# A change to a kernel

A Trainium2 kernel in raw Bass. Each change is traced through the code before it is run; then its result is given, and at the end why.

## The inputs

From the reference program:

~~~python
D_MODEL = 1024
BATCH = 1
SEQ = 1024
DEPTH = 1
D_PLE = 256
D_MIX = D_MODEL
ATTN_HEADS = 8
HEAD_DIM = 64
D_ATTN = ATTN_HEADS * HEAD_DIM
POOL_WINDOWS = (2, 4, 8, 16)
POOL_GROUPS = len(POOL_WINDOWS)
D_POOL = D_MIX - D_ATTN
POOL_CH = D_POOL // POOL_GROUPS
D_IN = 3 * D_ATTN + ATTN_HEADS + D_POOL
D_FF = int(math.ceil(8 * D_MODEL / 3 / 256) * 256)
Q_BLOCK = 128
RMS_EPS = 1e-6
DEPTH_2 = 2
CHUNK = 64
MEM_LEN = 256
MEM_HEADS = 4
MEM_W = MEM_HEADS * HEAD_DIM
MIX_W = D_MODEL
BR_W = MIX_W - MEM_W
A_HEADS = BR_W // HEAD_DIM
B_HEADS = BR_W // (2 * HEAD_DIM)
LORA_W = 64
LORA_A = 64
N_A = DEPTH_2 // 2
N_B = DEPTH_2 - N_A
A_SHIFT = 3 * BR_W + LORA_W + LORA_A
A_IN = A_SHIFT + BR_W + 2 * MEM_W
B_IN = 2 * BR_W + 2 * MEM_W
NORM_EPS = 1e-6
LNX_EPS = 64e-5
_drawn_inputs = setup_inputs
def setup_inputs(seed=0):
    out = dict(first_inputs(seed))
    for name, value in second_inputs(seed + 1).items():
        if name != "x":
            out[name + "_2"] = value
    return out
def setup_inputs(seed=0):
    import zlib
    import numpy as np
    out = dict(_drawn_inputs(seed))
    spreads = {}
    factors = {'mem_norm_2': 8.0,
     'a_w2_2': 8.398,
     'a_lnx_b_2': 13.529,
     'b_lam_k1_2': 4.654,
     'b_subln_2': 15.966,
     'a_a0_2': 6.11,
     'a_k_k_2': 6.032,
     'a_k_a_2': 4.831,
     'a_lnx_w_2': 4.992,
     'kv_norm_2': 3.589}
    for name, (base, spread) in spreads.items():
        noise = np.random.default_rng([zlib.crc32(name.encode()), seed]).standard_normal(out[name].shape)
        drawn = base * np.exp(spread * noise) if base else spread * noise
        out[name] = __import__('jax').numpy.asarray(drawn.astype(out[name].dtype))
    for name, factor in factors.items():
        out[name] = (out[name] * factor).astype(out[name].dtype)
    return out
~~~

## The kernel

This version passes the check below. Parts that the changes do not touch are left out, as marked.

~~~python
import itertools
import math
from contextlib import ExitStack
import numpy as np
import concourse.bass as bass
import concourse.mybir as mybir
F32 = mybir.dt.float32
F32R = mybir.dt.float32r
F16 = mybir.dt.float16
I32 = mybir.dt.int32
ALU = mybir.AluOpType
ACT = mybir.ActivationFunctionType
AX = mybir.AxisListType
P = 128
D = 1024
S = 1024
KT = D // P
ST = S // P
HALF = 512
EPS = 1e-6
NEG = -1.0e30
LN_SET, LN_EXP_SET = 5, 6
HD = 64
ATT_H = 8
ATT_W = ATT_H * HD
POOL_G = 4
LEAD = 16
# ... lines 28 to 31 left out
MEM_W = 256
BR = 768
BT = BR // P
LORA = 64
LNX_EPS = 64e-5
CH = 64
NCH = S // CH
# ... lines 39 to 45 stand in the diff
    ("a_lnx_w_2", 6), ("a_lnx_b_2", 6), ("kv_norm_2", 8), ("b_subln_2", 1),
]
class Signal:
    def __init__(self, sem, table, first):
        self.sem, self.table, self.first, self.n = sem, table, first, 0
    def up(self, event, by=1):
        self.n += by
        assert not self.first or event not in self.table, event
        self.table[event] = self.n
        return self.sem, by
    def at(self, event):
        if self.first:
            return self.sem, self.table.get(event, 1)
        return self.sem, self.table[event]
# ... lines 60 to 70 left out
    def __init__(self, shared, name):
        self.shared, self.name = shared, name
    def up(self, event, by=1):
        return self.shared.up((self.name, event), by)
    def at(self, event):
        return self.shared.at((self.name, event))
class Signals:
    def __init__(self, nc, ctx, known):
        self.nc, self.ctx, self.known, self.by_name = nc, ctx, known, {}
        self.first = "built" not in known
# ... lines 81 to 93 left out
class Kernel:
    X, XH, XL, RING = 0, 8192, 16384, 24576
    SLOTS, SLOT = 4, 2048
    CONST = RING + SLOTS * SLOT
    F = CONST + 2432
    COLS = 53200
    R = F + 15360
    def __init__(self, nc, ctx, A, out, known):
        self.nc, self.A, self.out = nc, A, out
        self.s = Signals(nc, ctx, known)
        self.base = (nc.sbuf_base + 63) // 64 * 64
        self.pieces = {}
# ... lines 106 to 108 left out
        self.ring = tuple(self.RING + j * self.SLOT for j in range(self.SLOTS))
# ... lines 110 to 114 left out
        self.col = self.CONST
        self.ident, self.ones, self.block64 = self.const(P), self.const(P), self.const(P)
        self.n_vec = sum(n for _, n in VEC_ROWS)
        self.vecs = self.const(self.n_vec)
        self.vec, at = {}, 0
# ... lines 120 to 123 left out
        self.rtok, self.carry = self.const(ST, 4), self.const(32)
        self.tok, self.neg_half = self.const(4, ST, 8), self.const(1)
        self.low = self.const(CH)
        self.up_col = self.col
        self.up, self.upi, self.eye = self.const(CH), self.const(CH), self.const(CH)
# ... lines 129 to 134 left out
        self.hi, self.lo = self.tiles(self.XH), self.tiles(self.XL)
# ... lines 136 to 154 left out
        if (col, n) not in self.pieces:
# ... lines 156 to 177 left out
class Step:
    weights = ()
    fills_ring = prepares = False
    paces, slots = True, 0
    def __init__(self, k):
        self.k, self.s, self.id = k, k.s, k.new_id()
    def plan(self):
        pass
    def sp(self, sp):
        pass
    def pe(self, pe):
        pass
    def act(self, act):
        pass
    def dve(self, dve):
        pass
    def pool(self, pool):
        pass
class Prepare(Step):
    prepares = True
    def __init__(self, k, one=False):
        super().__init__(k)
        self.one = one
class Ring(Step):
    def __init__(self, k, slots):
        super().__init__(k)
        self.slots = tuple(slots)
# ... lines 205 to 237 left out
    def __init__(self, k, **events):
        super().__init__(k)
        self.events = events
# ... lines 241 to 243 left out
    def sp(self, sp):
        self.wait(sp, "sp")
    def pe(self, pe):
        self.wait(pe, "pe")
    def act(self, act):
        self.wait(act, "act")
    def dve(self, dve):
        self.wait(dve, "dve")
    def pool(self, pool):
        self.wait(pool, "pool")
class Squares:
    def __init__(self, k, col, n):
        self.bufs, self.n = [k.at(col + j * HALF, HALF) for j in range(n)], 0
        self.had = [None] * n
    def turn(self, event):
        j = self.n % len(self.bufs)
        self.n += 1
        was, self.had[j] = self.had[j], event
        return self.bufs[j], was
# ... lines 263 to 287 stand in the diff
        pool.memset(k.eps, EPS)
        pool.memset(k.neg_half, -0.5)
        pool.memset(k.ident, 0.0).then_inc(*s.made.up("ident0"))
        pool.wait_ge(*s.made.at("ident0"))
        pool.affine_select(k.ident, k.ident, [[-1, P]], ALU.not_equal, 1.0, base=0,
                           channel_multiplier=1).then_inc(*s.made.up("ident"))
# ... lines 294 to 299 stand in the diff
        self.rows = begin.rows
    def pe(self, pe):
        k, s, ps = self.k, self.s, self.k.ps
        name, n = VEC_ROWS[-1]
        pe.wait_ge(*s.dma_vec.at((name, 0)))
        pe.transpose(ps[:, 3, 0:P], self.rows[:, 0, :], k.ident)
        pe.transpose(ps[:, 3, P:2 * P], self.rows[:, 1, :], k.ident).then_inc(*s.turn.up("vecs"))
        k.free[3] = ("step_dve", "vecs")
    def dve(self, dve):
        k, s, ps = self.k, self.s, self.k.ps
        dve.wait_ge(*s.turn.at("vecs"))
        dve.tensor_copy(k.vecs, ps[:, 3, 0:k.n_vec]).then_inc(*s.step_dve.up("vecs"))
    def pool(self, pool):
        pool.wait_ge(*self.s.step_dve.at("vecs"))
class Constants(Step):
    def __init__(self, k):
        super().__init__(k)
        at = k.R
# ... lines 318 to 323 left out
    def pool(self, pool):
        k, s = self.k, self.s
        for h in range(2):
            pool.iota(self.ri[64 * h:64 * h + 64], [[0, CH]], base=0, channel_multiplier=1).then_inc(*s.made.up(("row", h)))
            pool.wait_ge(*s.made.at(("row", h)))
        pool.iota(self.ci, [[1, CH]], base=0, channel_multiplier=0).then_inc(*s.made.up("iota"))
# ... lines 330 to 334 left out
        pool.memset(self.keep, 1.0).then_inc(*s.made.up("sets"))
        pool.wait_ge(*s.made.at("sets"))
        for h in range(2):
            o = 64 * h
            pool.memset(k.block64[o:o + 64, o:o + 64], 1.0 / 64).then_inc(*s.made.up(("block", h)))
            pool.wait_ge(*s.made.at(("block", h)))
            for p in range(BT):
                pool.memset(k.sel[o:o + 64, p, 2 * p + h:2 * p + h + 1], 1.0).then_inc(*s.made.up(("sel", h, p)))
                pool.wait_ge(*s.made.at(("sel", h, p)))
        pool.affine_select(self.keep[0:12], self.keep[0:12], [[1, BR]], ALU.is_ge, 0.0, base=0,
                           channel_multiplier=-64).then_inc(*s.made.up("keep"))
        pool.wait_ge(*s.made.at("keep"))
        pool.affine_select(k.selt[0:12], self.keep[0:12], [[-1, BR]], ALU.is_ge, 0.0, base=63,
                           channel_multiplier=64).then_inc(*s.made.up("all"))
        pool.wait_ge(*s.made.at("all"))
    def dve(self, dve):
        k, s = self.k, self.s
        dve.wait_ge(*s.made.at("iota"))
# ... lines 353 to 365 left out
            ins = dve.tensor_copy(self.sf[j], self.si[j])
        ins.then_inc(*s.step_dve.up("levels"))
        dve.wait_ge(*s.step_dve.at("levels"))
# ... lines 369 to 379 stand in the diff
        self.hi, self.lo, self.ready, self.by, self.waited = hi, lo, ready, by, set()
    def wait(self, pe, s, q, first):
        h = first // self.by
        if (q, h) not in self.waited:
            self.waited.add((q, h))
            for name, event in self.ready(q, h):
                pe.wait_ge(*s[name].at(event))
class RowNorm(Step):
    def __init__(self, k, i, row, dma, junk, hi, lo, col, n_cols=D):
        super().__init__(k)
        self.i, self.row, self.dma, self.junk, self.hi, self.lo = i, row, dma, junk, hi, lo
        self.n = n_cols // P
        self.ss, self.r = col[:, 0:1], col[:, 1:2]
        self.bank, self.scaled = 4 + 2 * (i % 2), ("row_scaled", self.id)
    def act(self, act):
        k, s = self.k, self.s
        act.wait_ge(*s[self.dma[0]].at(self.dma[1]))
        act.activation(self.junk, self.row, ACT.Square, accum_out=self.ss).then_inc(*s.row_sq.up(self.id))
        act.wait_ge(*s.row_sq.at(self.id))
        k.functions(act, LN_EXP_SET)
        act.activation(self.r, self.ss, ACT.Ln, bias=k.eps, scale=1.0 / D).then_inc(*s.step_act.up((self.id, "ln")))
        act.wait_ge(*s.step_act.at((self.id, "ln")))
        act.activation(self.r, self.r, ACT.Exp, scale=-0.5).then_inc(*s.row_r.up(self.id))
    def dve(self, dve):
# ... lines 404 to 409 stand in the diff
        self.row = row
    def pe(self, pe):
        k, s, row = self.k, self.s, self.row
        pe.wait_ge(*s.made.at("ident"))
# ... lines 414 to 418 left out
        ins.then_inc(*s.turn.up(row.id))
        k.free[row.bank] = k.free[row.bank + 1] = ("lo_of_x_dve", row.id)
class SplitRow(Step):
    def __init__(self, k, row):
        super().__init__(k)
        self.row = row
    def turned(self):
        return self.k.banks(self.row.bank).rearrange("p (a b) -> p a b", a=self.row.n)
    def act(self, act):
        s, row = self.s, self.row
        act.wait_ge(*s.turn.at(row.id))
        act.copy(row.hi, self.turned()).then_inc(*s.hi_of_x.up(row.id))
    def dve(self, dve):
        s, row = self.s, self.row
        dve.wait_ge(*s.hi_of_x.at(row.id))
        dve.tensor_tensor(row.lo, self.turned(), row.hi.bitcast(F32), ALU.subtract).then_inc(*s.lo_of_x_dve.up(row.id))
class OutRows:
    def __init__(self, k, stat, y, gain, gain_event, hn, row_hi, row_lo, x_events, y_free=None):
        self.k, self.s, self.id, self.stat, self.gain, self.gain_event, self.hn = k, k.s, k.new_id(), k.tok[:, stat], gain, gain_event, hn
        self.y, self.x_events = y, x_events
        self.y_free = y_free or (lambda j: [("row_added", (self.id, j - 4))] if j > 3 else [])
        self.rows = [NormedRow(k, self, j, row_hi, row_lo) for j in range(ST)] if hn else None
# ... lines 441 to 444 left out
class RowSum(Step):
    def __init__(self, k, of, j):
        super().__init__(k)
        self.of, self.j, self.stat = of, j, of.stat[:, j]
    def dve(self, dve):
        s, of, j, stat = self.s, self.of, self.j, self.stat
        dve.wait_ge(*s.row_sq.at((of.id, j, 1)))
        dve.scalar_tensor_tensor(stat[:, 2:3], stat[:, 0:1], D * EPS, stat[:, 1:2], ALU.add, ALU.add).then_inc(*s.row_sum.up((of.id, j)))
    def pool(self, pool):
        s, of, j, stat = self.s, self.of, self.j, self.stat
        pool.wait_ge(*s.row_sum.at((of.id, j)))
        pool.tensor_tensor(stat[:, 3:4], stat[:, 2:3], self.k.neg_half, ALU.pow).then_inc(*s.row_pow.up((of.id, j)))
class RowAdd(Step):
    def __init__(self, k, of, j, events):
        super().__init__(k)
        self.of, self.j, self.events = of, j, events
    def dve(self, dve):
        k, s, of, j = self.k, self.s, self.of, self.j
# ... lines 463 to 469 left out
class RowSquare(Step):
    def __init__(self, k, of, j, events):
        super().__init__(k)
        self.of, self.j, self.events, self.row = of, j, events, of.rows[j]
    def act(self, act):
        k, s, of, j = self.k, self.s, self.of, self.j
# ... lines 476 to 479 left out
    def pool(self, pool):
        k, s, of, j = self.k, self.s, self.of, self.j
        ms, mean, r = (of.stat[:, j, c:c + 1] for c in (4, 5, 6))
# ... lines 483 to 488 left out
class NormedRow:
    def __init__(self, k, of, j, row_hi, row_lo):
        tok = slice(j * P, (j + 1) * P)
        self.id, self.n, self.bank = k.new_id(), KT, 4 + 2 * (j % 2)
        self.row, self.scaled = of.hn(j), ("row_normed", (of.id, j))
        self.hi, self.lo = row_hi[:, :, tok], row_lo[:, :, tok]
class FfnRow(Step):
    def __init__(self, k, of, j, p, junk):
        super().__init__(k)
        self.of, self.j, self.p, self.junk, self.stat = of, j, p, junk, of.stat[:, j]
    def act(self, act):
        s, of, j = self.s, self.of, self.j
# ... lines 501 to 503 left out
        act.activation(self.junk, of.y(j), ACT.Square, accum_out=self.stat[:, 0:1]).then_inc(*s.row_sq.up((of.id, j, 0)))
    def pool(self, pool):
        k, s, of, j, stat = self.k, self.s, self.of, self.j, self.stat
# ... lines 507 to 516 left out
def row_plan(k, of, j, keep=(), added=(), squared=()):
    steps = [RowAdd(k, of, j, added)]
# ... lines 519 to 521 left out
def out_plan(k, of, keep=lambda j: ()):
    plan = {}
    turned = lambda j: [("turn", of.rows[j - 2].id)] if of.rows and j > 1 else []
# ... lines 525 to 531 left out
def row_gain(k, n, at, row, events=()):
    return Dma(k, k.at(at, D), row.partition_broadcast(P), f"dma_gain{n % 2}", events)
class XRows:
    def __init__(self, k, of):
        self.id, self.hn = of.id, lambda j: k.x[:, j, :]
class Rsqrt(Step):
    def __init__(self, k, acc, out, bank, width, summed):
        super().__init__(k)
        self.acc, self.out, self.bank, self.width, self.summed = acc, out, bank, width, summed
        self.n = acc.shape[1]
# ... lines 542 to 555 left out
    def __init__(self, k, tiles, acc, waits=()):
# ... lines 557 to 580 left out
    def __init__(self, k, src, nk, n, gain=None, only=None, hold=0):
        self.k, self.s, self.src, self.nk, self.n, self.gain = k, k.s, src, nk, n, gain
        self.only, self.hold = only, hold
        self.id = k.new_id()
# ... lines 585 to 587 left out
        k, at = self.k, slot
        self.slot, self.before = slot, before
        self.raw = k.at(at, self.nk, self.n)
        self.lo, self.hi = k.rounded(at, self.nk, self.n), k.rounded(at + 1024, self.nk, self.n)
# ... lines 592 to 598 left out
    def __init__(self, k, w):
        super().__init__(k)
        self.w = w
# ... lines 602 to 607 left out
    def __init__(self, k, w):
        super().__init__(k)
        self.w = w
# ... lines 611 to 616 left out
    def __init__(self, k, w):
        super().__init__(k)
        self.w = w
# ... lines 620 to 626 left out
    def dve(self, dve):
        s, w = self.s, self.w
        dve.wait_ge(*s.w_hi.at(w.id))
        dve.tensor_tensor(w.lo, w.raw, w.hi.bitcast(F32), ALU.subtract).then_inc(*s.w_lo.up(w.id))
class Product(Step):
    def __init__(self, k, w, x, evict, i, h=0, n=HALF, col=0):
# ... lines 633 to 662 left out
    def act(self, act):
        self.evict.act(act, self)
    def dve(self, dve):
        self.evict.dve(dve, self)
    def pool(self, pool):
        self.evict.pool(pool, self)
    def sp(self, sp):
        self.evict.sp(sp, self)
class TokenProduct(Step):
    def __init__(self, k, pieces, x, j, evict, n, c=0):
        super().__init__(k)
        self.weights, self.x, self.j, self.evict, self.n, self.c = tuple(pieces), x, j, evict, n, c
        self.tok = slice(j * P, (j + 1) * P)
# ... lines 676 to 685 left out
        return sum(w.nk for w in self.weights)
    def pe(self, pe, units=None):
        k, s, x, nk = self.k, self.s, self.x, self.units()
# ... lines 689 to 704 left out
    def act(self, act):
        self.evict.act(act, self)
    def dve(self, dve):
        self.evict.dve(dve, self)
    def pool(self, pool):
        self.evict.pool(pool, self)
class Part(Step):
    def __init__(self, k, of, units, act_later=False):
        super().__init__(k)
        self.of, self.at, self.weights, self.act_later = of, units, of.weights, act_later
        self.first, self.last = units[0] == 0, units[-1] == of.units() - 1
# ... lines 716 to 721 left out
    def dve(self, dve):
        if self.last:
            self.of.dve(dve)
    def act(self, act):
        if self.last and not self.act_later:
            self.of.act(act)
class Evict:
    def __init__(self, k, dst, scale=1.0):
        self.k, self.s, self.dst, self.scale = k, k.s, dst, scale
# ... lines 731 to 734 left out
    def act(self, act, st):
        if st.h == 0:
            act.wait_ge(*self.s.linear.at(st.id))
            act.activation(self.dst(st.i)[:, st.span], st.out, ACT.Copy, scale=self.scale).then_inc(*self.s.copied_act.up(st.id))
    def dve(self, dve, st):
        if st.h:
            dve.wait_ge(*self.s.linear.at(st.id))
            dve.tensor_scalar(self.dst(st.i)[:, st.span], st.out, self.scale, None, ALU.mult).then_inc(*self.s.copied_dve.up(st.id))
    def pool(self, pool, st):
        pass
    def sp(self, sp, st):
        pass
class EvictRows(Evict):
    def __init__(self, k, of):
        super().__init__(k, None)
        self.of = of
# ... lines 751 to 753 left out
        s, of, j, c = self.s, self.of, st.j, st.c
# ... lines 755 to 757 left out
        act.activation(of.part(j, c), st.out, ACT.Square, accum_out=of.stat[:, j, c:c + 1]).then_inc(*s.row_sq.up((of.id, j, c)))
    def dve(self, dve, st):
        s, of, j, c = self.s, self.of, st.j, st.c
# ... lines 761 to 784 left out
    def dve(self, dve, st):
        pass
# ... lines 787 to 794 left out
    def act(self, act, st):
        pass
# ... lines 797 to 812 left out
    def __init__(self, k, dst, bias):
        super().__init__(k, dst)
        self.bias = bias
    def freed(self, st):
        return "copied_dve", st.id
    def act(self, act, st):
        pass
# ... lines 820 to 830 left out
    def __init__(self, k, dst, zt, dz, mu):
        super().__init__(k, dst)
        self.zt, self.dz, self.mu = zt, dz, mu
        self.seq = []
# ... lines 835 to 838 left out
    def act(self, act, st):
        pass
# ... lines 841 to 864 left out
        self.bufs, self.row = bufs, row
# ... lines 866 to 872 left out
    def dve(self, dve, st):
        pass
# ... lines 875 to 886 left out
    def __init__(self, k, bufs, gated, row, count):
        super().__init__(k, bufs, row, count)
        self.gated = gated
# ... lines 890 to 915 left out
    def __init__(self, k, of):
        super().__init__(k)
        self.of = of
    def act(self, act):
        self.of.act(act)
    def pool(self, pool):
        self.of.pool(pool)
    def sp(self, sp):
        self.of.sp(sp)
# ... lines 925 to 927 left out
    def __init__(self, k, z, a, one, copied):
        super().__init__(k)
        self.z, self.a, self.one, self.copied = z, a, one, copied
# ... lines 931 to 939 left out
        act.activation(self.a, self.a, ACT.Ln, bias=self.k.ones[0:ATT_H, 0:1]).then_inc(*s.step_act.up("softplus"))
# ... lines 941 to 954 left out
    def __init__(self, k, u, sums, inv, pw, mix, copied):
        super().__init__(k)
        self.u, self.sums, self.inv, self.pw, self.mix, self.copied = u, sums, inv, pw, mix, copied
    def sp(self, sp):
        w = self.k.A["w_pool"].rearrange("l g a b -> (l g a) b").rearrange("(g a) b -> a g b", a=P)
        sp.dma_start(self.pw, w).then_inc(*self.s.dma_pool.up("w_pool", 16))
# ... lines 961 to 990 left out
        first, rest = slice(LEAD, LEAD + win), slice(LEAD + win, LEAD + S)
        dve.tensor_tensor(cur[:, first], cur[:, first], self.inv[:, 0:win], ALU.mult).then_inc(*s.step_dve.up(("mean", g)))
# ... lines 993 to 1003 left out
    def __init__(self, k, of, g):
        super().__init__(k)
        self.of, self.g = of, g
    def dve(self, dve):
        dve.wait_ge(*self.s.step_dve.at("sums"))
        self.of.group_dve(dve, self.g)
class PoolProduct(Step):
    def __init__(self, k, of, g):
        super().__init__(k)
        self.of, self.g, self.bank = of, g, 4 + 2 * (g % 2)
# ... lines 1014 to 1063 left out
    steps = [MixSplit(k, None, tiles[0], None, h, src, op, factor, waits)]
# ... lines 1065 to 1071 left out
        self.hi, self.lo = ([k.rounded(at + (b + q) * S, S) for q in range(2)] for b in (2, 4))
# ... lines 1073 to 1100 left out
    def __init__(self, k, ws, hidden, y, p, j, c, bank=None):
# ... lines 1102 to 1109 left out
        k, s, hid, tok = self.k, self.s, self.hidden, slice(self.j * P, (self.j + 1) * P)
# ... lines 1111 to 1130 left out
    def __init__(self, k, rows, events):
        super().__init__(k)
        self.rows, self.events = rows, events
# ... lines 1134 to 1141 left out
        self.rows, self.f, self.h, self.op, self.done, self.bank = rows, f, h, op, done, 6 + f
# ... lines 1143 to 1162 left out
    def __init__(self, k, out, src, name, events=()):
        super().__init__(k)
        self.out, self.src, self.name, self.events = out, src, name, events
# ... lines 1166 to 1173 left out
    def __init__(self, k, n, q, keys, v, out, sc, pt, on, nkeys, bias, diff=False, out_banks=2, ready=lambda i, iq: ()):
        self.k, self.s, self.id = k, k.s, k.new_id()
        self.n, self.q, self.keys, self.v, self.out, self.nkeys, self.bias, self.diff = n, q, keys, v, out, nkeys, bias, diff
# ... lines 1177 to 1264 left out
    def __init__(self, k, of, i, iq):
        super().__init__(k)
        self.of, self.i, self.iq = of, i, iq
class Alone(Step):
    def __init__(self, k, step, engine):
        super().__init__(k)
        self.step, self.engine = step, engine
    def sp(self, sp):
        if self.engine == "sp":
            self.step.sp(sp)
# ... lines 1275 to 1277 left out
    def act(self, act):
        if self.engine == "act":
            self.step.act(act)
    def dve(self, dve):
        if self.engine == "dve":
            self.step.dve(dve)
    def pool(self, pool):
        if self.engine == "pool":
            self.step.pool(pool)
class Scores(AttentionStep):
    def sp(self, sp):
        if self.iq == 0:
            self.of.bias.sp_pair(sp, self.of, self.i)
    def pool(self, pool):
        self.of.bias.pool_scores(pool, self.of, self.i, self.iq)
# ... lines 1293 to 1313 left out
    def __init__(self, k, of, i, iq, heads=(0, 1)):
        super().__init__(k, of, i, iq)
        self.heads = heads
# ... lines 1317 to 1333 left out
    def __init__(self, k, of, i, iq, heads=(0, 1)):
        super().__init__(k, of, i, iq)
        self.heads = heads
# ... lines 1337 to 1502 left out
    def __init__(self, k, bias, att):
        super().__init__(k)
        self.bias, self.att = bias, att
    def sp(self, sp):
        self.bias.load(sp, 0)
    def pool(self, pool):
        self.bias.pool_scores(pool, self.att, 0, 0)
class AlibiStrip:
    def __init__(self, k, strip):
        self.k, self.s, self.strip = k, k.s, strip
# ... lines 1513 to 1580 left out
    def __init__(self, k, of, t):
        super().__init__(k)
        self.of, self.t = of, t
# ... lines 1584 to 1649 left out
    def __init__(self, k, key, sq, rs12):
        super().__init__(k)
        self.key, self.sqs, self.n2 = key, sq, rs12[0:12, :]
# ... lines 1653 to 1739 left out
    def sp(self, sp):
        pass
# ... lines 1742 to 1755 left out
    def act(self, act):
        self.run_parts("ACT", dict(L=lambda m: self.low_rank_act(act, m), E=lambda m: self.elementwise_act(act, m), P=lambda m: self.products_act(act, m),
                            I=lambda m: self.inverse_act(act, m), S=lambda m: self.state_act(act, m)))
# ... lines 1759 to 1771 left out
    def pool(self, pool):
        self.run_parts("POOL", dict(L=lambda m: self.nothing(2), E=lambda m: self.elementwise_pool(pool, m), P=lambda m: self.products_pool(pool, m),
                            I=lambda m: self.nothing(13), S=lambda m: self.nothing(4)))
# ... lines 1775 to 2157 left out
class SubNorm:
    def __init__(self, k, mix, sub):
        self.k, self.mix, self.sub = k, mix, sub
        self.banks = [[2, 3, 4, 5, 6, 7], [2, 3, 4, 5, 6, 7]]
    def begin(self, h, pairs):
# ... lines 2163 to 2165 left out
    def done(self, h, p):
# ... lines 2167 to 2203 left out
    def __init__(self, k, rwkv):
        super().__init__(k)
        self.wa2 = rwkv.wa2
# ... lines 2207 to 2213 left out
    def __init__(self, k, reset, centre):
        super().__init__(k)
        self.reset, self.centre = reset, centre
# ... lines 2217 to 2222 left out
class LambdaRows(Step):
    def __init__(self, k, at):
        super().__init__(k)
        self.lam = [k.at(at + 64 * j, HD) for j in range(4)]
    def sp(self, sp):
        s = self.s
        for a, n in zip(self.lam, ("q1", "k1", "q2", "k2")):
            sp.dma_start(a, self.k.A[f"b_lam_{n}_2"].rearrange("l a -> (l a)").partition_broadcast(P)).then_inc(*s.dma_lam.up(n, 16))
class Lambda(Step):
# ... lines 2232 to 2236 left out
    def pool(self, pool):
        pool.iota(self.dist, [[-1, S]], base=S - P, channel_multiplier=1,
                  allow_small_or_imprecise_dtypes=True).then_inc(*self.s.made.up("dist"))
    def act(self, act):
        s = self.s
        act.wait_ge(*s.made.at("dist"))
# ... lines 2243 to 2246 left out
    def dve(self, dve):
        s, lam, e = self.s, self.lam, self.e
        dve.wait_ge(*s.dma_lam.at("k2"))
        for j in range(2):
            dve.tensor_tensor(lam[2 * j], lam[2 * j], lam[2 * j + 1], ALU.mult).then_inc(*s.step_dve.up(("lam", j)))
            dve.wait_ge(*s.step_dve.at(("lam", j)))
            dve.tensor_reduce(e[j], lam[2 * j], AX.X, ALU.add).then_inc(*s.step_dve.up(("lam_sum", j)))
# ... lines 2254 to 2263 left out
    def __init__(self, k, lora, last):
        super().__init__(k)
        self.lora, self.last = lora, last
    def act(self, act):
        act.wait_ge(*self.s.shifted.at(self.last))
        self.k.act_set = None
        act.activation(self.lora, self.lora, ACT.Tanh).then_inc(*self.s.step_act.up("lora"))
def flat(w):
    return w.rearrange("l a b -> (l a) b")
def halves_of(a):
    return [a[:, h * HALF:(h + 1) * HALF] for h in range(2)]
def columns(k, w, col, nk=KT, gain=None, n=P):
    return Weights(k, w.rearrange("(k p) n -> p k n", p=P)[:, :, col:col + n], nk, n, gain)
def token_pieces(k, w, col, n, gain=None, only=None, hold=0):
    nk = 1024 // n
    src = w.rearrange("(k p) n -> p k n", p=P)[:, :, col:col + n]
    return [Weights(k, src[:, q:q + nk, :], nk, n, None if gain is None else gain[:, q:q + nk], only, hold * (q // nk)) for q in range(0, KT, nk)]
def front(tiles):
    n = Kernel.SLOTS
    return [(t, h) for h in range(2) for t in tiles[:n]] + [(t, h) for t in tiles[n:] for h in range(2)]
def weave(main, *extra):
    out = []
    for i in range(len(main) + 1):
# ... lines 2287 to 2295 left out
def tiles_of(a):
    return [a[:, j, :] for j in range(a.shape[1])]
def span_of(h):
    return slice(h * HALF, (h + 1) * HALF)
def mixer(k):
    A, F, X, V = k.A, k.F, k.X, k.vec
    w_in, w_out = flat(A["w_in"]), flat(A["w_out"])
    x_rows = A["x"].rearrange("b s d -> (b s) d")
    q, key, v = k.at(F, 4, S), k.at(F + 4096, 4, S), k.at(F + 8192, ST, ATT_W)
# ... lines 2305 to 2325 stand in the diff
    pooling = Pooling(k, u, sums, k.at(X + 7280, LEAD), k.at(F + 16400, POOL_G, P), mixp,
                      [("copied_act", of[3, 0].id), ("copied_dve", of[3, 1].id)])
    groups, pprods = [PoolGroup(k, pooling, g) for g in range(4)], [PoolProduct(k, pooling, g) for g in range(4)]
# ... lines 2329 to 2355 stand in the diff
    r_a, r_p = k.halves(F + 4096), k.halves(F + 5120)
    pool_sq, att_sq = ([SumSquares(k, [m[:, span_of(h)] for m in tiles], r[h]) for h in range(2)] for tiles, r in ((mixp, r_p), (mix[:4], r_a)))
    pool_r, att_r = ([Rsqrt(k, r[h], r[h], b + h, ATT_W, sq[h].summed) for h in range(2)] for r, b, sq in ((r_p, 4, pool_sq), (r_a, 6, att_sq)))
    op = Operand(k.hi, k.lo[4:] + k.lo[:4], None)
# ... lines 2360 to 2365 left out
    for layer in range(2):
        g, w, to = V["mem_norm_2"][:, layer * KT:(layer + 1) * KT], A["w_mem_kv_2"][layer], kv[layer]
        ev = Evict(k, lambda i, to=to: to[:, i * MEM:(i + 1) * MEM])
        kv_prods += [Product(k, columns(k, w, i * P, gain=g), mop, ev, i, 0, MEM) for i in range(2)]
        pieces = token_pieces(k, w, MEM_W, MEM_W, g)
        prods = [TokenProduct(k, pieces, mop, j, EvictTokens(k, lambda j, to=to: to[:, (2 + j) * MEM:(3 + j) * MEM]), MEM_W) for j in range(2)]
# ... lines 2372 to 2378 stand in the diff
    x_back = [Dma(k, k.x[:, 4 * h:4 * h + 4, :], x_rows[h * HALF:(h + 1) * HALF, :].rearrange("(j p) d -> p j d", p=P), f"dma_x{4 + h}",
                  [("lo_of_x_dve", (splits[1][0].key, 6)), ("lo_of_x_pool", (splits[1][0].key, 7))] if h == 0 else [("linear", kv_prods[-1].id)])
              for h in range(2)]
    y = k.at(F, 2, 2048)
    made = OutRows(k, 0, lambda j: y[:, :, j % 4 * HALF:j % 4 * HALF + HALF], k.at(F + 6144, D), gain_row.event(), lambda j: k.at(F + 4096 + j % 2 * D, D),
                   row_hi, row_lo, lambda j: [x_back[j // 4].event()])
    main = out_products(k, pieces, op, made)
# ... lines 2386 to 2393 left out
def feed_forward(k):
    A, F, V = k.A, k.F, k.vec
# ... lines 2396 to 2401 left out
    done = [("linear", k.out_done)]
    gain_rows = [row_gain(k, 1, F + 14336, A["g_ffn_post"].rearrange("l d -> (l d)"), done), row_gain(k, 0, F + 16384, A["g_ple"].rearrange("l d -> (l d)"))]
    for p in range(FT // 2):
        ids = [4 * p + j for j in range(4)]
        ws = {i: columns(k, w[i % 2], i // 2 * P, gain=V["g_ffn_pre"]) for i in ids}
# ... lines 2407 to 2411 left out
    row_hi, row_lo = k.rounded(k.XH, KT, S), k.rounded(k.XL, KT, S)
# ... lines 2413 to 2420 left out
    turn = [PleTurn(k, rows, f, h, pt, down[8 * h + 7].id) for h in range(2) for f in range(2)]
    pt.ready = lambda q, h: [("lo_of_x_dve", turn[2 * h + q].id)]
    w_ple = flat(A["w_ple_proj"]).rearrange("(k p) n -> p k n", p=P)
    pieces = [Weights(k, w_ple[:, :, c * HALF:(c + 1) * HALF], 2, HALF) for c in range(2)]
# ... lines 2425 to 2439 left out
    turned, added = [("turn", turn[3].id)], [("row_added", (ffn.id, ST - 1))]
# ... lines 2441 to 2446 left out
    pieces = [token_pieces(k, flat(A["w_ple_gate"]), c * HALF, HALF) for c in range(2)]
    main = [TokenProduct(k, pieces[c], op, j, gate, HALF, c) for c in range(2) for j in range(ST)]
# ... lines 2449 to 2460 left out
def layer_a(k):
    A, F, X, V = k.A, k.F, k.X, k.vec
    w_in = flat(A["a_w_in_2"])
    r, key, v, lora = k.at(X, BT, S), k.at(F, BT, S), k.at(F + 8192, BT, S), k.at(F + 16384, S)
    zt, dz = [k.at(F + 6144 + j * (HALF + 1), HALF + 1) for j in range(3)], k.halves(F + 14336)
    x, gain, late = k.xs, V["pre_norm_2"][:, 0:KT], k.late
# ... lines 2467 to 2472 left out
    jobs = [(j * P, z, j) for j in range(12, 16)] + [(mem0 + j * P, ev_m, j) for j in range(2)]
# ... lines 2474 to 2478 left out
    ws = [columns(k, w_in, col, gain=gain) for col, _, _ in jobs]
    main = [Product(k, ws[t], x, jobs[t][1], jobs[t][2], h) for t, h in order]
# ... lines 2481 to 2504 left out
def finish_layer(k, layer, stored, norm, fetch):
    A, F, X, V = k.A, k.F, k.X, k.vec
# ... lines 2507 to 2513 left out
    pieces = [token_pieces(k, A["w_out_2"][layer], c * HALF, HALF, None, only, hold) for c, only, hold in ((0, base, 0), (1, (*ext, F + 8192), 0))]
# ... lines 2515 to 2519 left out
    row_hi, row_lo = k.rounded(k.XH, KT, S), k.rounded(k.XL, KT, S)
    rows = OutRows(k, 3, lambda j: y[:, :, j % 4 * HALF:j % 4 * HALF + HALF], k.at(F + 14336, D), gain_row.event(),
                   None if layer else lambda j: k.at(F + 12288 + j % 2 * D, D), row_hi, row_lo, lambda j: [back[j // 4].event()])
    main = out_products(k, pieces, op, rows)
# ... lines 2524 to 2536 left out
    one, two = splits
# ... lines 2538 to 2549 left out
def layer_b(k):
    A, F, X, V = k.A, k.F, k.X, k.vec
    w_in, w_kv = flat(A["b_w_in_2"]), A["w_kv_2"]
# ... lines 2553 to 2558 left out
    jobs = [(w_kv, i * P, kvn, ev_k, i) for i in range(4)] + [(w_in, 2 * BR + i * P, pre, ev_m, i) for i in range(2)]
    jobs += [(w_kv, i * P, kvn, ev_k, i) for i in range(4, BT)]
    order = front(range(len(jobs)))
    ws = [columns(k, w, col, gain=g) for w, col, g, _, _ in jobs]
    main = [Product(k, ws[t], x, jobs[t][3], jobs[t][4], h) for t, h in order]
    of = {(jobs[t][3], jobs[t][4], h): main[n].id for n, (t, h) in enumerate(order)}
    for col, n in ((0, HALF), (HALF, BR - HALF)):
        pieces = token_pieces(k, w_kv, BR + col, n, kvn)
        main += [TokenProduct(k, pieces, x, j, EvictTokens(k, lambda j, col=col, n=n: v[:, j, col:col + n]), n) for j in range(ST)]
    of_v = [("tokens_act", main[-2].id), ("tokens_dve", main[-1].id)]
# ... lines 2569 to 2579 left out
    ws = [columns(k, w_in, i * P, gain=pre) for i in range(BT)]
    main = [Product(k, ws[i], x, ev_q, i, h) for i in range(BT) for h in range(2)]
# ... lines 2582 to 2586 left out
    jobs = [(BR + i * P, gates[0], i) for i in range(BT)] + [(2 * BR + MEM_W + i * P, gates[1], i) for i in range(2)]
    ws = [columns(k, w_in, col, gain=pre) for col, _, _ in jobs]
# ... lines 2589 to 2591 left out
    att = Attention(k, BT, lambda i: q[:, i, :], lambda i: key[:, i, :], lambda i, j: v[:, j, i * P:(i + 1) * P],
# ... lines 2593 to 2619 left out
def with_weights(k, steps):
    pieces, uses = [], {}
    for i, st in enumerate(steps):
        for w in st.weights:
            if w.id not in uses:
                pieces.append(w)
                uses[w.id] = [i, i]
            uses[w.id][1] = i
    busy = [i for i, st in enumerate(steps) if st.fills_ring]
# ... lines 2629 to 2636 stand in the diff
            i, now = rings.pop(0)
            ends.update({slot: max(ends.get(slot, 0), i + 1) for slot in now if slot not in there})
            there = now
        slot = min((slot for slot in there if w.only is None or slot in w.only), key=lambda slot: ends[slot])
        at = max([at, ends[slot]] + [b + 1 for b in busy if b < begin])
        w.place(slot, slots.get(slot))
        slots[slot], ends[slot] = w, end + 1
# ... lines 2644 to 2692 left out
def kernel(**inputs):
# ... lines 2694 to 2699 left out
    for _ in range(2):
        nc = _bacc.Bacc("TRN2", target_bir_lowering=False, num_devices=1)
        A = {n: nc.dram_tensor(f"in_{n}", arrays[f"in_{n}"].shape, _mybir.dt.float32, kind="ExternalInput").ap()
# ... lines 2703 to 2707 left out
~~~

## The check

Each version is built for the chip and then run in the instruction-level simulator with its race detector on. The run must end, and the outputs must be finite and agree with the reference within bounds. A version can fail by a data race, a semaphore race, a deadlock, NaN or inf, wrong values, a read of memory that it has not written, or a refusal by the build. The simulator fills memory that was never written with NaN and refuses most reads of bytes that still belong to an earlier tile. The race detector takes semaphore waits and drains, with what follows from them, as order. Queue order serves between TensorE's matmuls and transposes, except in the row-tile case below; on another engine it does not order a compute instruction's write after an earlier compute instruction's read, whatever the distance. It also counts as data races, when nothing orders them, two engines on one PSUM bank and 32-partition quadrant, reads included; two matmuls from different row tiles of one tiling mode into one bank and quadrant; and two Pool instructions in which different Q7 cores both read or both write the same 16 partitions, the cores being counted from each operand's start partition. A wait on an engine's compute instruction covers its earlier compute instructions. Most reads of SBUF or PSUM bytes last written under another tensor's name are refused, padding included.

## Change 1, to the kernel above

~~~diff
--- before.py
+++ after.py
@@ -39,7 +39,7 @@
 LAM_INIT = 0.8 - 0.6 * math.exp(-0.3)
 DECAY_C = math.exp(-0.5)
 VEC_ROWS = [
-    ("g_mix_pre", 8), ("g_attn_grp", 4), ("g_pool_grp", 4), ("pool_scale", 4),
+    ("g_attn_grp", 4), ("g_pool_grp", 4), ("pool_scale", 4),
     ("g_ffn_pre", 8), ("pre_norm_2", 16),
     ("mem_norm_2", 16), ("a_shift_mu_2", 19),
     ("a_w0_2", 6), ("a_a0_2", 6), ("a_k_k_2", 6), ("a_k_a_2", 6), ("a_r_k_2", 6),
@@ -263,25 +263,12 @@
 class Begin(Step):
     def __init__(self, k):
         super().__init__(k)
-        self.rows = k.at(k.R, 2, P)
+        self.rows, self.gain = k.at(k.R, 2, P), k.at(k.F + 16384, D)
     def sp(self, sp):
         k, s = self.k, self.s
         x = k.A["x"].rearrange("b s d -> (b s) d")
-        for i in range(2):
-            sp.dma_start(k.at(k.X + i * D, D), x[i * P:(i + 1) * P, :]).then_inc(*s[f"dma_x{i}"].up(0, 16))
-        sp.wait_ge(*s.made.at("rows"))
-        at = 0
-        for name, n in VEC_ROWS:
-            v = k.A[name]
-            flat = v if len(v.shape) == 1 else v.rearrange("a b -> (a b)") if len(v.shape) == 2 else v.rearrange("a b d -> (a b d)")
-            v = flat.rearrange("(r p) -> r p", p=P)
-            done = 0
-            while done < n:
-                m = min(n - done, P - at % P)
-                sp.dma_start(self.rows[at % P:at % P + m, at // P, :], v[done:done + m, :]).then_inc(*s.dma_vec.up((name, done), 16))
-                at, done = at + m, done + m
-        for i in range(2, 4):
-            sp.dma_start(k.at(k.X + i * D, D), x[i * P:(i + 1) * P, :]).then_inc(*s[f"dma_x{i}"].up(0, 16))
+        sp.dma_start(k.at(k.X, D), x[0:P, :]).then_inc(*s.dma_x0.up(0, 16))
+        sp.dma_start(self.gain, k.A["g_mix_pre"].rearrange("l d -> (l d)").partition_broadcast(P)).then_inc(*s.dma_gain1.up("first", 16))
     def pool(self, pool):
         k, s = self.k, self.s
         pool.memset(self.rows, 0.0).then_inc(*s.made.up("rows"))
@@ -294,6 +281,7 @@
         pool.memset(k.ones, 1.0).then_inc(*s.made.up("ones"))
     def act(self, act):
         act.wait_ge(*self.s.made.at("ones"))
+        act.activation(self.k.tok[:, 0, 0, 7:8], self.k.ones[:, 0:1], ACT.Square)
 class Vectors(Step):
     def __init__(self, k, begin):
         super().__init__(k)
@@ -369,11 +357,31 @@
         for j in range(6):
             dve.scalar_tensor_tensor(k.masks16[:, j, :], self.sf[j], 1.0, k.up, ALU.is_equal, ALU.mult)
         dve.tensor_copy(k.eye16, k.eye).then_inc(*s.step_dve.up("masks"))
-class LastRows(Step):
+class VectorRows(Step):
+    def __init__(self, k, begin):
+        super().__init__(k)
+        self.rows = begin.rows
+    def sp(self, sp):
+        k, s = self.k, self.s
+        sp.wait_ge(*s.made.at("rows"))
+        at = 0
+        for name, n in VEC_ROWS:
+            v = k.A[name]
+            flat = v if len(v.shape) == 1 else v.rearrange("a b -> (a b)") if len(v.shape) == 2 else v.rearrange("a b d -> (a b d)")
+            v = flat.rearrange("(r p) -> r p", p=P)
+            done = 0
+            while done < n:
+                m = min(n - done, P - at % P)
+                sp.dma_start(self.rows[at % P:at % P + m, at // P, :], v[done:done + m, :]).then_inc(*s.dma_vec.up((name, done), 16))
+                at, done = at + m, done + m
+class MoreRows(Step):
+    def __init__(self, k, rows):
+        super().__init__(k)
+        self.rows = rows
     def sp(self, sp):
         k, s = self.k, self.s
         x = k.A["x"].rearrange("b s d -> (b s) d")
-        for i in range(4, ST):
+        for i in self.rows:
             sp.dma_start(k.at(k.X + i * D, D), x[i * P:(i + 1) * P, :]).then_inc(*s[f"dma_x{i}"].up(0, 16))
 class Operand:
     def __init__(self, hi, lo, ready, by=HALF):
@@ -404,6 +412,27 @@
         k, s = self.k, self.s
         dve.wait_ge(*s.row_r.at(self.id))
         dve.tensor_scalar(self.row, self.row, self.r, None, ALU.mult).then_inc(*s.row_scaled.up(self.id))
+class FirstRow(RowNorm):
+    def __init__(self, k, i, row, dma, junk, hi, lo, col, gain, before):
+        super().__init__(k, i, row, dma, junk, hi, lo, col)
+        self.gain, self.before, self.mean = gain, before, col[:, 2:3]
+    def act(self, act):
+        s = self.s
+        act.wait_ge(*s[self.dma[0]].at(self.dma[1]))
+        if self.before:
+            act.wait_ge(*s.row_sq.at(self.before.id))
+        act.activation(self.junk, self.row, ACT.Square, accum_out=self.ss).then_inc(*s.row_sq.up(self.id))
+    def pool(self, pool):
+        k, s = self.k, self.s
+        pool.wait_ge(*s.row_sq.at(self.id))
+        pool.tensor_scalar(self.mean, self.ss, 1.0 / D, EPS, ALU.mult, ALU.add).then_inc(*s.row_mean.up(self.id))
+        pool.wait_ge(*s.row_mean.at(self.id))
+        pool.tensor_tensor(self.r, self.mean, k.neg_half, ALU.pow).then_inc(*s.row_pow.up(self.id))
+    def dve(self, dve):
+        s = self.s
+        dve.wait_ge(*s.dma_gain1.at("first"))
+        dve.wait_ge(*s.row_pow.at(self.id))
+        dve.scalar_tensor_tensor(self.row, self.row, self.r, self.gain, ALU.mult, ALU.mult).then_inc(*s.row_scaled.up(self.id))
 class TurnRow(Step):
     def __init__(self, k, row):
         super().__init__(k)
@@ -2305,21 +2334,29 @@
     u = k.at(X, POOL_G, LEAD + S)
     row_hi, row_lo = k.rounded(k.XH, KT, S), k.rounded(k.XL, KT, S)
     toks = [slice(i * P, (i + 1) * P) for i in range(ST)]
-    rows = [RowNorm(k, i, k.at(X + i * D, D), (f"dma_x{i}", 0), k.at(F + i * D, D), row_hi[:, :, toks[i]], row_lo[:, :, toks[i]],
-                    k.rtok[:, i, :]) for i in range(ST)]
+    begin = Begin(k)
+    rows = []
+    for i in range(ST):
+        rows.append(FirstRow(k, i, k.at(X + i * D, D), (f"dma_x{i}", 0), k.at(F + 12288 + i % 3 * D, D), row_hi[:, :, toks[i]], row_lo[:, :, toks[i]],
+                             k.rtok[:, i, :], begin.gain, rows[i - 3] if i > 2 else None))
     split, turned = [SplitRow(k, row) for row in rows], [TurnRow(k, row) for row in rows]
-    xs = Operand(tiles_of(row_hi), tiles_of(row_lo), lambda q, h: [("lo_of_x_dve", rows[4 * h + i].id) for i in range(4)] if q == 0 else [])
-    begin = Begin(k)
-    yield from [begin, LastRows(k), rows[0], turned[0], rows[1], split[0], turned[1], Vectors(k, begin), rows[2], split[1], turned[2], rows[3], split[2],
-                turned[3], split[3], Prepare(k), *rows[4:]]
+    xs = Operand(tiles_of(row_hi), tiles_of(row_lo), lambda q, j: [("lo_of_x_dve", rows[j].id)] if q == 0 else [], P)
+    xs_half = Operand(xs.hi, xs.lo, lambda q, h: [("lo_of_x_dve", rows[4 * h + i].id) for i in range(4)] if q == 0 else [])
+    room = (F, F + 2048, F + 4096, F + 6144)
+    one = [Prepare(k, True) for _ in range(4)]
+    yield from [begin, Ring(k, room[:2]), MoreRows(k, [1]), Ring(k, room), MoreRows(k, [2, 3]), MoreRows(k, range(4, ST)), VectorRows(k, begin),
+                rows[0], one[0], turned[0], split[0], one[1], rows[1], one[2], turned[1], split[1], one[3], rows[2], rows[3]]
     fz, fa, fone = (k.at(F + 12288 + j * S, S) for j in range(3))
-    gain, u0 = V["g_mix_pre"], 3 * ATT_W + ATT_H
+    u0 = 3 * ATT_W + ATT_H
     ev_u, ev_f = Evict(k, lambda i: u[:, i, LEAD:]), EvictForget(k, fz, k.stat[0:ATT_H, 0:1])
     ev_q, ev_k = Evict(k, lambda i: q[:, i, :], 0.125), Evict(k, lambda i: key[:, i, :])
+    pieces = token_pieces(k, w_in, 2 * ATT_W, ATT_W, None, room)
+    vprods = [TokenProduct(k, pieces, xs, j, EvictTokens(k, lambda j: v[:, j, :]), ATT_W) for j in range(ST)]
+    of_v = [("tokens_act", vprods[-2].id), ("tokens_dve", vprods[-1].id)]
     jobs = [(u0 + i * P, ev_u, i) for i in range(4)] + [(3 * ATT_W, ev_f, 0)]
     jobs += [(i * P, ev_q, i) for i in range(4)] + [(ATT_W + i * P, ev_k, i) for i in range(4)]
-    ws = [columns(k, w_in, col, gain=gain) for col, _, _ in jobs]
-    main = [Product(k, ws[t], xs, jobs[t][1], jobs[t][2], h) for t, h in front(range(len(jobs)))]
+    ws = [columns(k, w_in, col) for col, _, _ in jobs]
+    main = [Product(k, ws[t], xs_half, jobs[t][1], jobs[t][2], h) for t, h in front(range(len(jobs)))]
     of = dict(zip(front(range(len(jobs))), main))
     sums = [[k.at(X + 4160, LEAD + S), k.at(X + 5200, LEAD + S)], [k.at(X + 6240, LEAD + S), k.at(F + 15360, LEAD + S)]]
     mixp = [k.at(X + g * S, S) for g in range(4)]
@@ -2329,27 +2366,25 @@
     used = [("lo_of_x_dve", rows[ST - 1].id)]
     mem_rows = [k.at(F + 12288 + j * D, D) for j in range(2)]
     load_mem = [Dma(k, mem_rows[j], A["mem_2"].rearrange("b m d -> (b m) d")[toks[j], :], f"dma_x{j}") for j in range(2)]
-    yield from weave(main, (1, [turned[4]]), (2, [turned[5], split[4], Constants(k)]), (3, [turned[6], split[5]]), (4, [split[6], turned[7], split[7]]),
-                     (4, [After(k, act=used, dve=used, pool=used)]), (9, [After(k, dve=[("made", "all")]), pooling]),
-                     (11, [Forget(k, fz[0:ATT_H], fa[0:ATT_H], fone[0:ATT_H], of[4, 1].id)]),
-                     (12, [groups[0]]), (13, [groups[1], pprods[0]]), (15, [pprods[1]]), (17, [groups[2]]), (20, [pprods[2]]), (22, [groups[3]]),
-                     (25, [pprods[3]]), (25, load_mem))
-    pieces = token_pieces(k, w_in, 2 * ATT_W, ATT_W, gain)
     m_hi, m_lo = k.rounded(X + 4096, KT, MEM), k.rounded(X + 6144, KT, MEM)
     mem = [RowNorm(k, i, mem_rows[i], load_mem[i].event(), k.at(F + 14336, D), m_hi[:, :, toks[i]], m_lo[:, :, toks[i]], k.rtok[:, i, :])
            for i in range(2)]
     pooled = [("pooled", 3)]
-    vprods = [TokenProduct(k, pieces, xs, j, EvictTokens(k, lambda j: v[:, j, :]), ATT_W) for j in range(ST)]
-    of_v = [("tokens_act", vprods[-2].id), ("tokens_dve", vprods[-1].id)]
     mix = [k.at(k.XL + (4 + j) * S, S) for j in range(4)] + mixp
     bias = ForgetBiasRows(k, F + 12288, [F + 14336, k.XH + 5632, F + 15360, k.XH + 6656])
     of_qk = lambda i: [("copied_dve" if h else "copied_act", of[5 + 4 * j + i, h].id) for j in range(2) for h in range(2)]
     att = Attention(k, 4, lambda i: q[:, i, :], lambda i: key[:, i, :], lambda i, j: v[:, j, toks[i]], lambda i, iq: mix[i][:, toks[iq]],
                     k.XH, (k.XH + 4096, k.XH + 4608, F + 16912, F + 17424), k.XH + 5120, lambda iq: (iq + 1) * P, bias, ready=lambda i, iq: of_v + of_qk(i))
-    turned = [("turn", st.id) for st in mem]
-    yield from weave(vprods, (2, [mem[0]]), (3, [mem[1], TurnRow(k, mem[0])]), (4, [TurnRow(k, mem[1]), After(k, act=pooled, dve=pooled, pool=pooled)]),
-                     (5, [SplitRow(k, mem[0])]), (6, [SplitRow(k, mem[1]), After(k, sp=turned, pool=turned), FirstBias(k, bias, att)]))
-    x_read = [("linear", vprods[-1].id)]
+    mem_turned = [("turn", st.id) for st in mem]
+    yield Ring(k, room + k.ring)
+    yield from weave(vprods + main, *[(j + 1, [turned[j + 2], split[j + 2], *rows[j + 4:j + 5]]) for j in range(ST - 2)],
+                     (5, [Vectors(k, begin)]), (7, [Constants(k), After(k, act=used, dve=used, pool=used)]),
+                     (17, [After(k, dve=[("made", "all")]), pooling]), (18, [Forget(k, fz[0:ATT_H], fa[0:ATT_H], fone[0:ATT_H], of[4, 1].id)]),
+                     (19, [groups[0]]), (20, [groups[1], pprods[0]]), (22, [pprods[1], groups[2]]), (24, [pprods[2], groups[3]]), (25, load_mem),
+                     (27, [pprods[3], mem[0]]), (28, [mem[1], TurnRow(k, mem[0])]), (29, [TurnRow(k, mem[1]), After(k, act=pooled, dve=pooled, pool=pooled)]),
+                     (30, [SplitRow(k, mem[0])]), (31, [SplitRow(k, mem[1]), After(k, sp=mem_turned, pool=mem_turned), FirstBias(k, bias, att)]))
+    yield Ring(k, k.ring)
+    x_read = [("linear", main[-1].id)]
     yield After(k, pool=x_read)
     yield from att.steps_across(lambda t, place: [Prepare(k, True)] if place == 3 and t % 2 and t < 12 else [])
     yield Join(k)
@@ -2372,7 +2407,7 @@
         kv_prods += prods
         k.kv_stored.append(Dma(k, k.scratch["memkv"][layer], to, f"dma_x{2 + layer}",
                                [("tokens_act", prods[0].id), ("tokens_dve", prods[1].id)]))
-    gains = k.vecs[:, 8:16]
+    gains = k.vecs[:, 0:8]
     base, ext = k.ring, (F + 8192, F + 10240, F + 14336)
     pieces = [token_pieces(k, w_out, c * HALF, HALF, gains, only, hold) for c, only, hold in ((0, base, 0), (1, (*ext, F + 12288), 2))]
     gain_row = row_gain(k, 0, F + 6144, A["g_mix_post"].rearrange("l d -> (l d)"))
@@ -2629,8 +2664,8 @@
     products = [i for i, st in enumerate(steps) if st.weights and st.paces]
     rings = [(i, st.slots) for i, st in enumerate(steps) if st.slots]
     prepare = [i for i, st in enumerate(steps) if st.prepares]
-    slots, ends, before = {}, dict(zip(k.ring, (1, 1, 2, 2))), {i: [] for i in range(len(steps) + 1)}
-    at, there = 1, k.ring
+    slots, ends, before = {}, {}, {i: [] for i in range(len(steps) + 1)}
+    at, there = 1, ()
     for w in pieces:
         begin, end = uses[w.id]
         while rings and rings[0][0] < begin:
~~~

### Trace

1. Hunks in order.
 - `VEC_ROWS` loses `g_mix_pre`, moving every vector index down by 8.
 - `Begin` loads x row tile 0 and a broadcast gain at `k.F + 16384`, on `dma_x0` and `dma_gain1`. Its ACT part gains a Square into `tok[:, 0, 0, 7:8]`.
 - `LastRows` becomes `VectorRows` and `MoreRows`.
 - `FirstRow` adds a Pool power and a DVE scale by the gain.
 - `mixer` runs the v products first, with weights in `room = (F, F+2048, F+4096, F+6144)`. It adds `Ring` steps and moves the woven steps.
 - `gains` becomes `k.vecs[:, 0:8]`.
 - `with_weights` starts with `ends = {}` and `there = ()`.

2. Vector indices. Without `g_mix_pre`, `g_attn_grp` and `g_pool_grp` fill rows 0 to 7. The old `8:16` named the same pair, so `0:8` matches. `g_mix_pre` is now multiplied into the row in `FirstRow.dve`, and `columns(k, w_in, col)` takes no gain. The arithmetic agrees.

3. Begin's ACT operation. It reads `k.ones[:, 0:1]` after waiting for `made` "ones". Column 7 is written with no increment. The printed statistics use columns 0 to 6, so no printed reader depends on it.

4. `FirstRow`. Pool waits `row_sq`, writes `mean`, waits `row_mean`, and writes `r` with `row_pow`. DVE waits `dma_gain1` "first" and `row_pow`. All operands are in SBUF. `junk` cycles through three buffers from F+12288 to F+15360. Row 3 waits for `row_sq` of row 0 before reusing buffer 0. This closes on `if self.before:`.

5. Does anything overwrite the gain at F+16384..17408 too early? `Constants` starts at R = F+15360, and its full extent is left out. Its Pool part follows `Vectors.pool`, which waits for `step_dve` "vecs". `Vectors` is woven at 5 and `rows[7]` at 4, so that DVE increment covers the last gain read. On DVE, `split[7]` is woven at 6 and waits for `hi_of_x` of row 7, which follows the turn and `row_scaled`. The pool weights at F+16400 come at 17. By then SP must have refilled a room slot behind the v products, and those wait for `lo_of_x_dve` of row 7. No early overwrite is found.

6. Operand waits. `xs` now has `by=P`, so a token tile j waits for its own row. `xs_half` keeps the four-row waits for the 512-token products. Both match their users.

7. Slot placement for the v weights. There are four pieces, each with nk = 2 and n = 512, so raw 1024 columns plus hi 1024 columns. All are restricted to `room`. When the first is placed, every Ring step before vprods[0] has been popped, so `there = room + k.ring`. The pieces take room0 to room3, and all of them end at vprods[7].

8. Slot placement for `main`. The u, forget, q and k weights have `only` None, so all eight slots are candidates under `min(..., key=lambda slot: ends[slot])`. Write m for an index into `main`. `front` gives u0..u3 at m0..3 and again at m4..7, forget at m8,9, q0 at m10,11, q1 at m12,13, q2 at m14,15, q3 at m16,17, k0 at m18,19, k1 at m20,21, k2 at m22,23 and k3 at m24,25.
 - u0..u3: the ring slots are free from the Ring step and the room slots only after vprods[7]. They take ring0..3, with ends after m4, m5, m6 and m7.
 - forget: the room slots end before m4, so it takes room0 at F, ending after m9.
 - q0, q1, q2: room1, room2 and room3, ending after m11, m13 and m15.
 - q3: ring0 (free after m4). k0: ring1. k1: ring2. k2: ring3.
 - k3: the ends are now room0 after m9, room1 after m11, room2 after m13, room3 after m15, and the ring slots after m17 to m23. The minimum is room0, which is F.

9. Is room0 still free then? `q` is `k.at(F, 4, S)`, so q0 is F..F+1024 and q1 is F+1024..F+2048. `Weights.place` puts k3's raw and lo at F and its hi at F+1024, live until m25. The q0 evictions at m10 and m11 and the q1 evictions at m12 and m13 write exactly those bytes. `Ring(k, k.ring)`, which would withdraw room, stands after the whole weave. k3's `begin` is below it, so that Ring has not been popped.

10. Do the earlier room tenants clash too? forget at F ends at m9. ACT writes q0 only after `linear` of m10, which on the in-order PE covers m9. q0's weight at F+2048 is finished before q2 is written. q1's and q2's weights lie under `key`, which is written from m18. These close. Only the thirteenth weight, k3, wraps round into live q bytes.

11. Can any wait separate the two? The slot record `slots.get(slot)` passes only the previous weight, forget, as `before`. Nothing printed makes that load wait for a q event. `Evict.act` waits only for `linear` of its own product before writing q0's first half at F..F+512, and `Evict.dve` likewise writes F+512..F+1024. The k3 DMA becomes eligible from m10, the very step at which q0 is evicted. If ACT has already rounded k3 before that eviction, its write still meets DVE's lo write at F, since the eviction does not wait for `w_lo`. The exact placement of loads and preparation is left out, and `busy` can only move the load later, where it lands on a finished q0. Every such placement has two owners of F.

12. Consequences. The DMA of k3 and the q0 writes target the same SBUF with no order between them. Should some unseen wait order them, attention would read weight data as q, or k3's product would read q data as weight. That would appear as wrong values, or as a read of bytes under another tensor's name.

13. Weighing. Gain lifetime, junk reuse, vector indices and row waits close. The fault is the placement of k3 in room0 while q0 and q1 are stored there, which follows from the printed allocator and job order. It should be met first as unordered writes between the weight load or preparation and the q eviction at F, a data race. Wrong values or a refused read is the lesser possibility.

Verdict before the run: it fails with a data race (chance of passing: 6 in 100).

### Result

The version failed with a data race.

~~~text
RaceCondition: Single-core race (core 0)
WRITE(sb_49) without proper synchronization with prior op WRITE(sb_49) that updates s_dma_w35200 to 48, but this WRITE only waited on s_dma_w35200 >= 32. The prior op is SDMA packets on HWDGE queue of SP (qSPDynamicHW) engines 0,1,2,3,4,5,6,7,8,9,10,11,12,13,14,15 (#43 on engine 0).
Prior Instruction I-147 :  SP DMACopy wait:S[s_linear]>=18 out=[dt.float32@sb_49_set+35200:[[53200, 128], [128, 8], [1, 128]]] in=[dt.float32@in_w_in_set+896:[[2056, 128], [263168, 8], [1, 128]]] queue=qSPDynamicHW mode=Copy oob_is_err=True cce_op=AluOpType.bypass single_packet=False ant_dge_precooked=True  update:S[s_dma_w35200]+=16
Current Instruction I-21064 : ACT Activation wait:S[s_linear]>=19 out=[dt.float32@sb_49_set+35200:[[53200, 128], [1, 512]]] in=[dt.float32@ps_set+1536:[[4096, 128], [1, 512]], 0, 0.125, 0] func=ActivationFunctionType.Copy  update:S[s_copied_act]++1
~~~

## Trying a fix

Steps 8 to 11 found it: column 896 is k3, `sb_49` offset 35200 is F, 48 is its third load there; the Activation evicts q0. `linear` 18 is forget, 19 is q0. Key weights must stay in `k.ring`; `load_mem`, now likely short of waits at F+12288, needs a late product's.

~~~diff
--- before.py
+++ after.py
@@ -2302,6 +2302,6 @@
 def halves_of(a):
     return [a[:, h * HALF:(h + 1) * HALF] for h in range(2)]
-def columns(k, w, col, nk=KT, gain=None, n=P):
-    return Weights(k, w.rearrange("(k p) n -> p k n", p=P)[:, :, col:col + n], nk, n, gain)
+def columns(k, w, col, nk=KT, gain=None, n=P, only=None):
+    return Weights(k, w.rearrange("(k p) n -> p k n", p=P)[:, :, col:col + n], nk, n, gain, only)
 def token_pieces(k, w, col, n, gain=None, only=None, hold=0):
     nk = 1024 // n
@@ -2356,5 +2356,5 @@
     jobs = [(u0 + i * P, ev_u, i) for i in range(4)] + [(3 * ATT_W, ev_f, 0)]
     jobs += [(i * P, ev_q, i) for i in range(4)] + [(ATT_W + i * P, ev_k, i) for i in range(4)]
-    ws = [columns(k, w_in, col) for col, _, _ in jobs]
+    ws = [columns(k, w_in, col, only=k.ring if ev is ev_k else None) for col, ev, _ in jobs]
     main = [Product(k, ws[t], xs_half, jobs[t][1], jobs[t][2], h) for t, h in front(range(len(jobs)))]
     of = dict(zip(front(range(len(jobs))), main))
@@ -2366,5 +2366,5 @@
     used = [("lo_of_x_dve", rows[ST - 1].id)]
     mem_rows = [k.at(F + 12288 + j * D, D) for j in range(2)]
-    load_mem = [Dma(k, mem_rows[j], A["mem_2"].rearrange("b m d -> (b m) d")[toks[j], :], f"dma_x{j}") for j in range(2)]
+    load_mem = [Dma(k, mem_rows[j], A["mem_2"].rearrange("b m d -> (b m) d")[toks[j], :], f"dma_x{j}", [("linear", main[16].id)]) for j in range(2)]
     m_hi, m_lo = k.rounded(X + 4096, KT, MEM), k.rounded(X + 6144, KT, MEM)
     mem = [RowNorm(k, i, mem_rows[i], load_mem[i].event(), k.at(F + 14336, D), m_hi[:, :, toks[i]], m_lo[:, :, toks[i]], k.rtok[:, i, :])
~~~

With `only=k.ring`, k0 to k3 take ring1, ring2, ring3 and ring0; k3 follows q3, leaving six products for its load. No weight then lies on stored q or keys. `load_mem` waits for a product after `Forget`, and needs no later load to get there, so no cycle is seen. The left-out preparation schedule and the reuse of constants and forget buffers could still hide a second race, so passing is likely but not sure. Chance of passing: 66 in 100.

The patched version passed the check.

The run confirms that the patched version passes; it was not run on a chip. Keeping k3 in the ring cures the overlap, at the price of k3's early load into room0. "Key weights must stay in `k.ring`" is too wide: k0 to k2 were already there, and only k3 needed moving. The `load_mem` wait rests on a guess at left-out lines. No run tested it alone, so it may be more order than needed.

## Why change 1 failed

The rule comes from the message: a DMA's write and an engine's write to the same SBUF bytes need a wait or an explicit drain, or what follows from one, that orders them. Here order alone would not be enough, because one place cannot hold both a stored activation and a weight. Before the change these lines were protected by `there = k.ring`, which gave the allocator no activation space.

A chip would be harmed too (not run). The Trainium skill's DMA page says that only the full completion count shows landed data, and its overview says engines run independently.

The trace in hindsight. Steps 8 and 9 decided it, and both hold. Step 11 left the load placement open; the printed wait on linear 18 settles how early the load may start. Step 3 (the readers of `tok`) and step 5 (the extent of `Constants`) rested partly on left-out lines; the patched version keeps both places and passed the simulator.

To carry over. When a change lends activation space to a weight-slot allocator, assign every weight by hand until the lent slots are withdrawn, and compare each reuse with the outputs that those bytes hold, or are to receive, while the weight is there. Waiting for a slot's previous weight does not order its load against an eviction into the same columns.
